# Reordering of the two layer-norm, transpose and split phases across the vector, scalar, GpSimd and tensor engines

A Trainium2 kernel in raw Bass, reviewed for correctness before it was run.

## The reference

~~~python
import math
import jax, jax.numpy as jnp
from jax import lax
import numpy as np
D_MODEL = 2048
BATCH = 1
SEQ = 256
DEPTH = 1
MIX_WIDTH = D_MODEL
HGRN_WIDTH = MIX_WIDTH // 2
HGRN_DK = 128
HGRN_HEADS = HGRN_WIDTH // HGRN_DK
HGRN_DV = HGRN_WIDTH // HGRN_HEADS
FOURIER_WIDTH = MIX_WIDTH - HGRN_WIDTH
FOURIER_GROUPS = 4
FOURIER_GDIM = FOURIER_WIDTH // FOURIER_GROUPS
CHUNK = 64
D_FF = int(math.ceil((8 * D_MODEL / 3) / 256) * 256)
PROJ_WIDTH = 5 * HGRN_WIDTH + FOURIER_WIDTH
DEEPNORM_ALPHA = (2.0 * DEPTH) ** 0.25
DEEPNORM_BETA = (8.0 * DEPTH) ** -0.25
LN_EPS = 1e-5
RMS_EPS = 1e-6
kernel_name = "hgrn2_fourier_hybrid_deepnorm_encoder"
def _layernorm(x, g, b):
    xf = x.astype(jnp.float32)
    mu = jnp.mean(xf, axis=-1, keepdims=True)
    var = jnp.mean(jnp.square(xf - mu), axis=-1, keepdims=True)
    y = (xf - mu) * lax.rsqrt(var + LN_EPS) * g.astype(jnp.float32) + b.astype(jnp.float32)
    return y.astype(x.dtype)
def _chunk_recurrence(q, k, v, logf):
    B, T, H, K = q.shape
    V = v.shape[-1]
    N = T // CHUNK
    qc = q.reshape(B, N, CHUNK, H, K)
    kc = k.reshape(B, N, CHUNK, H, K)
    vc = v.reshape(B, N, CHUNK, H, V)
    bcum = jnp.cumsum(logf.reshape(B, N, CHUNK, H, K), axis=2)
    b_last = bcum[:, :, -1:]
    q_dec = qc * jnp.exp(bcum)
    k_inv = kc * jnp.exp(-bcum)
    k_end = kc * jnp.exp(b_last - bcum)
    scores = jnp.einsum('bnthk,bnshk->bnhts', q_dec, k_inv)
    tri = jnp.tril(jnp.ones((CHUNK, CHUNK), dtype=bool))
    scores = jnp.where(tri, scores, 0.0)
    o_intra = jnp.einsum('bnhts,bnshv->bnthv', scores, vc)
    d_state = jnp.einsum('bnshk,bnshv->bnhkv', k_end, vc)
    decay = jnp.exp(b_last[:, :, 0])
    def step(S, inp):
        d, ds = inp
        return d[..., None] * S + ds, S
    S0 = jnp.zeros((B, H, K, V), dtype=q.dtype)
    _, S_prev = lax.scan(step, S0, (jnp.moveaxis(decay, 1, 0), jnp.moveaxis(d_state, 1, 0)))
    S_prev = jnp.moveaxis(S_prev, 0, 1)
    o_inter = jnp.einsum('bnthk,bnhkv->bnthv', q_dec, S_prev)
    return (o_intra + o_inter).reshape(B, T, H, V)
def _forget(z, lb):
    f = lb + (1.0 - lb) * jax.nn.sigmoid(z.astype(jnp.float32))
    return jnp.log(f), 1.0 - f
def _hgrn2_group(q_raw, i_raw, zf, zb, g_raw, lb_f, lb_b, g_norm):
    B, T, _ = q_raw.shape
    shp_k = (B, T, HGRN_HEADS, HGRN_DK)
    shp_v = (B, T, HGRN_HEADS, HGRN_DV)
    q = jax.nn.silu(q_raw.astype(jnp.float32)).reshape(shp_k)
    v = i_raw.astype(jnp.float32).reshape(shp_v)
    logf_f, k_f = _forget(zf, lb_f)
    logf_b, k_b = _forget(zb, lb_b)
    o_fwd = _chunk_recurrence(q, k_f.reshape(shp_k), v, logf_f.reshape(shp_k))
    flip = lambda a: jnp.flip(a, axis=1)
    o_bwd = flip(_chunk_recurrence(flip(q), flip(k_b.reshape(shp_k)), flip(v), flip(logf_b.reshape(shp_k))))
    o = o_fwd + o_bwd
    o = o * lax.rsqrt(jnp.mean(jnp.square(o), axis=-1, keepdims=True) + RMS_EPS) * g_norm.astype(jnp.float32)
    o = o * jax.nn.silu(g_raw.astype(jnp.float32)).reshape(shp_v)
    return o.reshape(B, T, HGRN_WIDTH).astype(q_raw.dtype)
def _fourier_group(u):
    B, T, _ = u.shape
    ug = u.astype(jnp.float32).reshape(B, T, FOURIER_GROUPS, FOURIER_GDIM)
    y = jnp.real(jnp.fft.fft2(ug, axes=(1, 3), norm='ortho'))
    return y.reshape(B, T, FOURIER_WIDTH).astype(u.dtype)
def setup_inputs(seed: int = 0) -> dict:
    key = jax.random.key(seed)
    ks = jax.random.split(key, 16)
    f32 = jnp.float32
    x = jax.random.normal(ks[0], (BATCH, SEQ, D_MODEL), f32)
    ln_emb_g = 1.0 + 0.02 * jax.random.normal(ks[1], (D_MODEL,), f32)
    ln_emb_b = 0.02 * jax.random.normal(ks[2], (D_MODEL,), f32)
    w_in = jax.random.normal(ks[3], (DEPTH, D_MODEL, PROJ_WIDTH), f32) * D_MODEL ** -0.5
    lb_fwd_logits = 0.5 * jax.random.normal(ks[4], (DEPTH + 1, HGRN_WIDTH), f32)
    lb_bwd_logits = 0.5 * jax.random.normal(ks[5], (DEPTH + 1, HGRN_WIDTH), f32)
    g_norm = 1.0 + 0.02 * jax.random.normal(ks[6], (DEPTH, HGRN_DV), f32)
    w_out = jax.random.normal(ks[7], (DEPTH, MIX_WIDTH, D_MODEL), f32) * (MIX_WIDTH ** -0.5 * DEEPNORM_BETA)
    ln1_g = 1.0 + 0.02 * jax.random.normal(ks[8], (DEPTH, D_MODEL), f32)
    ln1_b = 0.02 * jax.random.normal(ks[9], (DEPTH, D_MODEL), f32)
    w_gate = jax.random.normal(ks[10], (DEPTH, D_MODEL, D_FF), f32) * D_MODEL ** -0.5
    w_up = jax.random.normal(ks[11], (DEPTH, D_MODEL, D_FF), f32) * D_MODEL ** -0.5
    w_down = jax.random.normal(ks[12], (DEPTH, D_FF, D_MODEL), f32) * (D_FF ** -0.5 * DEEPNORM_BETA)
    ln2_g = 1.0 + 0.02 * jax.random.normal(ks[13], (DEPTH, D_MODEL), f32)
    ln2_b = 0.02 * jax.random.normal(ks[14], (DEPTH, D_MODEL), f32)
    return {"x": x, "ln_emb_g": ln_emb_g, "ln_emb_b": ln_emb_b, "w_in": w_in,
            "lb_fwd_logits": lb_fwd_logits, "lb_bwd_logits": lb_bwd_logits, "g_norm": g_norm,
            "w_out": w_out, "ln1_g": ln1_g, "ln1_b": ln1_b, "w_gate": w_gate, "w_up": w_up,
            "w_down": w_down, "ln2_g": ln2_g, "ln2_b": ln2_b}
def reference(x, ln_emb_g, ln_emb_b, w_in, lb_fwd_logits, lb_bwd_logits, g_norm,
              w_out, ln1_g, ln1_b, w_gate, w_up, w_down, ln2_g, ln2_b):
    lb_fwd_all = jnp.cumsum(jax.nn.softmax(lb_fwd_logits.astype(jnp.float32), axis=0), axis=0)
    lb_bwd_all = jnp.cumsum(jax.nn.softmax(lb_bwd_logits.astype(jnp.float32), axis=0), axis=0)
    h = _layernorm(x, ln_emb_g, ln_emb_b)
    W = HGRN_WIDTH
    for l in range(DEPTH):
        u = h @ w_in[l]
        q_raw = u[..., 0 * W:1 * W]
        i_raw = u[..., 1 * W:2 * W]
        zf = u[..., 2 * W:3 * W]
        zb = u[..., 3 * W:4 * W]
        g_raw = u[..., 4 * W:5 * W]
        u_four = u[..., 5 * W:5 * W + FOURIER_WIDTH]
        o_hgrn = _hgrn2_group(q_raw, i_raw, zf, zb, g_raw, lb_fwd_all[l], lb_bwd_all[l], g_norm[l])
        o_four = _fourier_group(u_four)
        mix = jnp.concatenate([o_hgrn, o_four], axis=-1) @ w_out[l]
        h = _layernorm(DEEPNORM_ALPHA * h + mix, ln1_g[l], ln1_b[l])
        ffn = (jax.nn.silu(h @ w_gate[l]) * (h @ w_up[l])) @ w_down[l]
        h = _layernorm(DEEPNORM_ALPHA * h + ffn, ln2_g[l], ln2_b[l])
    return h
_drawn_inputs = setup_inputs
def setup_inputs(seed=0):
    import zlib
    import numpy as np
    out = dict(_drawn_inputs(seed))
    spreads = {}
    factors = {'lb_fwd_logits': 8.0,
     'lb_bwd_logits': 8.0,
     'g_norm': 8.0,
     'ln1_g': 2.746,
     'ln1_b': 2.669,
     'ln2_g': 2.774,
     'ln2_b': 2.788}
    for name, (base, spread) in spreads.items():
        noise = np.random.default_rng([zlib.crc32(name.encode()), seed]).standard_normal(out[name].shape)
        drawn = base * np.exp(spread * noise) if base else spread * noise
        out[name] = __import__('jax').numpy.asarray(drawn.astype(out[name].dtype))
    for name, factor in factors.items():
        out[name] = (out[name] * factor).astype(out[name].dtype)
    return out
~~~

## The kernel before

This version passed the check below.

Parts that the change does not touch are left out, as marked.

~~~python
import math
from contextlib import ExitStack
import concourse.bass as bass
from concourse import mybir
F32 = mybir.dt.float32
F32R = mybir.dt.float32r
U32 = mybir.dt.uint32
ALU = mybir.AluOpType
ACT = mybir.ActivationFunctionType
P = 128
T = 256
TT = T // P
D = 2048
KC = D // P
NB = 512
HEADS = 8
CH = 64
NCH = T // CH
FF = int(math.ceil((8 * D / 3) / 256) * 256)
FC = FF // P
GLU = FF // NB
RING = 4
SLOTS = KC // 2
DOWN_SLOTS = FC // 2
# ... lines 25 to 28 left out
ALPHA = 2.0 ** 0.25
LN_EPS = 1e-5
RMS_EPS = 1e-6
MIX_ORDER = [8, 10, 12, 0, 2, 14, 4, 6]
STATS = 6
VEC_ROWS = 96
SBUF_START = 16 * 1024 + 512
SBUF_END = 224 * 1024
def build(nc, A):
    with ExitStack() as ctx:
# ... lines 39 to 45 left out
        def sem(name):
            return ctx.enter_context(nc.semaphore(name))
# ... lines 48 to 112 left out
        acc = [ctx.enter_context(nc.psum_tensor(f"acc{i}", [P, TT, NB], F32)) for i in range(2)]
        bank = ctx.enter_context(nc.psum_tensor("bank", [P, 4, NB], F32))
# ... lines 115 to 186 left out
        def _(sp):
            for q in range(4):
                sp.dma_start(rows[:, :, q * NB:(q + 1) * NB],
                             x_rows[:, :, q * NB:(q + 1) * NB]).then_inc(x_landed[q], 16)
            def load_pair(head_pair, n0, first):
# ... lines 192 to 205 left out
            with sp.Fori(2, 5) as i:
                load_pair(i * (2 * P) - 2 * P, i * (2 * SLOTS) - 2 * SLOTS, False)
            for b in range(8, OUT0):
                col = 5 * 1024 + (b - 8) * NB if b < 10 else 4 * 1024 + (b - 10) * NB
                for s in range(SLOTS):
                    load(win_cols[s, :, :, col:col + NB], s % RING, b * SLOTS + s - RING + 1)
            with sp.Fori(1, D // NB + 1) as i:
                col = i * NB - NB
                for s in range(SLOTS):
                    load(wout_cols[MIX_ORDER[s] // 2, :, :, bass.ds(col, NB)], s % RING,
                         i * SLOTS + ((OUT0 - 1) * SLOTS + s - RING + 1))
            with sp.Fori(0, GLU) as i:
                col = sp.snap(i * NB)
                for which, cols in enumerate((wgate_cols, wup_cols)):
                    for s in range(SLOTS):
                        load(cols[s, :, :, bass.ds(col, NB)], s % RING,
                             i * (2 * SLOTS) + ((GLU0 + which) * SLOTS + s - RING + 1))
            with sp.Fori(0, D // NB // 2) as i:
                col = sp.snap(i * (2 * NB))
# ... lines 225 to 229 left out
            for q in range(4):
                for m in range(TT):
                    sp.wait_ge(out_ready, q * TT + m + 1)
                    sp.dma_start(out_rows[m][:, q * NB:(q + 1) * NB],
                                 rows[:, m, q * NB:(q + 1) * NB]).then_inc(out_landed, 16)
            sp.wait_ge(out_landed, 16 * 4 * TT)
        @block.gpsimd
        def _(pool):
            steps = [0]
            def then(ins):
                steps[0] += 1
                ins.then_inc(pool_step, 1)
                pool.wait_ge(pool_step, steps[0])
            then(pool.memset(minus_half[:, :], -0.5))
            def layer_norm_rstd(i):
                pool.wait_ge(var_ready, i + 1)
                then(pool.tensor_scalar(var_eps[:, :], mean_var[:, :, 1], 1.0, LN_EPS, ALU.mult, ALU.add))
                pool.tensor_tensor(rstd[:, :], var_eps[:, :], minus_half[:, :], ALU.pow).then_inc(rstd_ready, 1)
            def xT_lows(i):
                for s in range(SLOTS):
                    pool.wait_ge(turned_ready, SLOTS * i + s + 1)
                    pool.tensor_tensor(xT_lo[:, 2 * s:2 * s + 2, :], turned[s % 2][:, :, :],
                                       xT_hi[:, 2 * s:2 * s + 2, :], ALU.subtract).then_inc(xT_lo_ready, 1)
            layer_norm_rstd(0)
            xT_lows(0)
            for h in range(HEADS):
                pool.wait_ge(ssq_ready, 2 * (h + 1))
                then(pool.tensor_scalar(rms_in[:, :], ssq[:, :], 1.0 / P, RMS_EPS, ALU.mult, ALU.add))
                pool.tensor_tensor(rms[:, :], rms_in[:, :], minus_half[:, :], ALU.pow).then_inc(rms_ready, 1)
            layer_norm_rstd(1)
            xT_lows(1)
            layer_norm_rstd(2)
        @block.scalar
        def _(act):
            vec_src = [A["ln_emb_g"], A["ln_emb_b"], A["ln1_g"][0], A["ln1_b"][0]]
            for i, a in enumerate(vec_src):
                act.dma_start(vec_rows[i * KC:(i + 1) * KC, :],
# ... lines 267 to 270 left out
            act.dma_start(ident[:, :], A["consts"][:, 0:P]).then_inc(ident_landed, 16)
            def load_gamma_beta(g, b):
                for dst, src in ((gamma, g), (beta, b)):
                    act.dma_start(dst[:, :], src.rearrange("(a d) -> a d", a=1).broadcast_to([P, D]))\
                       .then_inc(gb_landed, 16)
            def load_constants():
                act.dma_start(consts[:, :], A["consts"][:, P:]).then_inc(consts_landed, 16)
                act.dma_start(dft_raw[:, :, :], A["dft"].rearrange("(m p) n -> p m n", p=P))\
                   .then_inc(consts_landed, 16)
                act.dma_start(g_norm[:, :], A["g_norm"].broadcast_to([P, P])).then_inc(consts_landed, 16)
            def split_hi(n, r, landed, used=None):
                act.wait_ge(slot_landed[r], landed)
                if used is not None:
                    act.wait_ge(slots_done, used)
                act.activation(w_hi[r][:, :, :], raw[r][:, :, :], ACT.Copy).then_inc(hi_ready, 1)
            def split(n):
                r, turn = n % RING, n // RING
                landed = 32 * (turn + 1) if n < 64 else 32 * 16 + 16 * (turn - 15)
                split_hi(n, r, landed, n - RING + 1 if n >= RING else None)
            def norm_pair(i, s):
                act.wait_ge(rows_turned, SLOTS * i + s + 1)
                for c in range(2):
                    k = 2 * s + c
                    col = 2 * KC * i + k
                    ins = act.activation(xT_hi[:, k, :], bank[:, s % 4, c * T:(c + 1) * T], ACT.Identity,
                                         bias=vecT[:, col + KC:col + KC + 1], scale=vecT[:, col:col + 1])
                ins.then_inc(xT_hi_ready, 1)
            for b in range(OUT0 + 1):
                for s in range(SLOTS):
                    split(b * SLOTS + s)
                    if b == 0:
                        if s == 0:
                            act.wait_ge(vec_ready, 1)
                        norm_pair(0, s)
                        if s == 0:
                            load_gamma_beta(A["ln_emb_g"], A["ln_emb_b"])
                        if s == 1:
                            load_constants()
                    if (b, s) == (1, 0):
                        act.wait_ge(lb_shifted, 1)
                        act.activation(lb_exp[:, :, :, :], lb_exp[:, :, :, :], ACT.Exp).then_inc(lb_exped, 1)
                    if (b, s) == (2, 0):
                        act.wait_ge(consts_landed, 48)
                        act.activation(dft_hi[:, :, :], dft_raw[:, :, :], ACT.Copy).then_inc(dft_hi_ready, 1)
                    if b < 9 and b % 2 == 1 and s == 3:
                        p = b // 2
                        act.wait_ge(slots_done, b * SLOTS)
                        if p:
                            act.wait_ge(z_turned, p)
                        act.activation(tok_z[:, :, :], acc[0][:, :, :], ACT.Sigmoid).then_inc(acc_read[0], 1)
                    if b < 9 and b % 2 == 1 and s in (6, 7):
                        p, d = b // 2, s - 6
                        act.wait_ge(z_turned, p + 1)
# ... lines 324 to 333 left out
                    if 2 <= b < 10 and b % 2 == 0 and s == 3:
                        p = b // 2 - 1
                        act.wait_ge(slots_done, b * SLOTS)
                        if p:
                            act.wait_ge(q_turned, p)
# ... lines 339 to 359 left out
                    if (b, s) in ((9, 3), (10, 6)):
                        i = b - 9
                        act.wait_ge(slots_done, b * SLOTS)
                        if i:
                            act.wait_ge(four1_done, 2)
# ... lines 365 to 378 left out
                    if (b, s) in ((11, 3), (12, 2)):
                        i = b - 11
                        act.wait_ge(slots_done, b * SLOTS)
                        if i:
                            act.wait_ge(gated_turned, 1)
                        else:
                            act.wait_ge(z_turned, 4)
                        act.activation(tok_z[:, :, :], acc[i][:, :, :], ACT.Sigmoid).then_inc(sig_ready, 1)
                    if (b, s) in ((12, 1), (12, 6)):
                        i = (0, 1)[s == 6]
                        act.wait_ge(gated_turned, i + 1)
                        for c in range(2):
                            k = 4 * i + 2 * c
                            act.activation(mix_hi[:, k:k + 2, :].rearrange("p c t -> p (c t)"),
                                           bank[:, 2 + c, :], ACT.Copy).then_inc(mix_hi_ready, 1)
            act.wait_ge(four2_done, 4)
            load_gamma_beta(A["ln1_g"][0], A["ln1_b"][0])
            for n in range((OUT0 + 1) * SLOTS, GLU0 * SLOTS):
                split(n)
            for n in range(GLU0 * SLOTS, (GLU0 + 2) * SLOTS):
                split(n)
                s = n - GLU0 * SLOTS
                if 2 <= s < 10:
                    norm_pair(1, s - 2)
                if s == SLOTS + 3:
                    act.wait_ge(slots_done, (GLU0 + 1) * SLOTS)
                    act.activation(silu[:, :, :], acc[0][:, :, :], ACT.Silu).then_inc(acc_read[0], 1)
            def act_columns(j, c):
                act.activation(act_hi[:, bass.ds(4 * j + 2 * c, 2), :].rearrange("p c t -> p (c t)"),
                               bank[:, c, :], ACT.Copy).then_inc(act_hi_ready, 1)
            with act.Fori(1, GLU) as j:
                for s in range(2 * SLOTS):
                    n = GLU0 * SLOTS + s
                    split_hi(n, s % RING, j * 64 + (16 * 16 + 16 * (n // RING + 1)), j * (2 * SLOTS) + (n - RING + 1))
                    if s in (5, 6):
                        act.wait_ge(act_turned, j)
                        act_columns(j - 1, s - 5)
                    if s == SLOTS + 3:
                        act.wait_ge(slots_done, j * (2 * SLOTS) + (GLU0 + 1) * SLOTS)
                        act.wait_ge(act_turned, j)
                        act.activation(silu[:, :, :], acc[0][:, :, :], ACT.Silu).then_inc(acc_read[0], 1)
            for n in range(DOWN_N0, DOWN_N0 + 4 * DOWN_SLOTS):
                split(n)
                if n == DOWN_N0:
                    act.wait_ge(act_turned, GLU)
                    act_columns(GLU - 1, 0)
                    act_columns(GLU - 1, 1)
                    act.wait_ge(residual_done, 16)
                    load_gamma_beta(A["ln2_g"][0], A["ln2_b"][0])
        @block.vector
        def _(dve):
            steps = [0]
            def then(ins):
                steps[0] += 1
                ins.then_inc(dve_step, 1)
                dve.wait_ge(dve_step, steps[0])
            def split(n, r=None):
                r = n % RING if r is None else r
                dve.wait_ge(hi_ready, n + 1)
                dve.tensor_tensor(w_lo[r][:, :, :], raw[r][:, :, :], w_hi[r][:, :, :],
                                  ALU.subtract).then_inc(lo_ready, 1)
            def row_stats(q, m):
                return dve.bn_stats(stats[:, m, q, :], rows[:, m, q * NB:(q + 1) * NB])
            def finish_stats():
                dve.bn_aggr(mean_var[:, 0, :], stats[:, 0, :, :].rearrange("p q s -> p (q s)"))
                dve.bn_aggr(mean_var[:, 1, :], stats[:, 1, :, :].rearrange("p q s -> p (q s)")).then_inc(var_ready, 1)
            def normalise(i):
                dve.wait_ge(rstd_ready, i + 1)
                for q in range(4):
                    for m in range(TT):
                        part = rows[:, m, q * NB:(q + 1) * NB]
                        ins = dve.tensor_scalar(part, part, mean_var[:, m, 0:1], rstd[:, m:m + 1],
                                                ALU.subtract, ALU.mult)
                    ins.then_inc(normed, 1)
            def norm_pair(i, s):
                dve.wait_ge(xT_hi_ready, SLOTS * i + s + 1)
                if SLOTS * i + s >= 2:
                    dve.wait_ge(xT_lo_ready, SLOTS * i + s - 1)
                for c in range(2):
                    col = 2 * KC * i + 2 * s + c
                    ins = dve.tensor_scalar(turned[s % 2][:, c, :], bank[:, s % 4, c * T:(c + 1) * T],
                                            vecT[:, col:col + 1], vecT[:, col + KC:col + KC + 1],
                                            ALU.mult, ALU.add)
                ins.then_inc(turned_ready, 1)
            def residual(i, m, q):
                cols = slice(q * NB, (q + 1) * NB)
                part = rows[:, m, cols]
                then(dve.scalar_tensor_tensor(part, part, ALPHA, gamma[:, cols], ALU.mult, ALU.mult))
                dve.scalar_tensor_tensor(part, beta[:, cols], ALPHA, part, ALU.mult, ALU.add)\
                   .then_inc(residual_done, 1)
            def add_block(b, q, i):
                a = b % 2
                dve.wait_ge(residual_done, 8 * (i + 1))
                part = rows[:, :, q * NB:(q + 1) * NB]
                ins = dve.tensor_tensor(part, part, acc[a][:, :, :], ALU.add).then_inc(acc_read[a], 1)
                dve.wait_ge(acc_read[a], b // 2 + 1)
                row_stats(q, 0)
                return row_stats(q, 1)
            for i in range(2):
                dve.memset(f[i][:, :, :, 0:1], 0.0)
                dve.memset(f[i][:, :, :, T + 1:T + 2], 0.0)
            dve.memset(heads_in[:, :, :], 0.0)
            dve.memset(scoresT[:, :, :, :], 0.0)
            for q in range(4):
                dve.wait_ge(x_landed[q], 16)
                for m in range(TT):
                    ins = row_stats(q, m)
                if q == 1:
                    dve.wait_ge(vec_turned, 1)
                    dve.tensor_copy(vecT[:, :], bank[:, 3, 0:VEC_ROWS]).then_inc(vec_ready, 1)
            then(ins)
            finish_stats()
            normalise(0)
            dve.wait_ge(vec_ready, 1)
            logits = vecT[:, 4 * KC:VEC_ROWS].rearrange("p (d l h) -> p d l h", d=2, l=2)
            def shift_logits():
                then(dve.tensor_tensor(lb_max[:, :, :], logits[:, :, 0, :], logits[:, :, 1, :], ALU.max))
                dve.tensor_tensor(lb_exp[:, :, 0, :], logits[:, :, 0, :], lb_max[:, :, :], ALU.subtract)
                dve.tensor_tensor(lb_exp[:, :, 1, :], logits[:, :, 1, :], lb_max[:, :, :],
                                  ALU.subtract).then_inc(lb_shifted, 1)
            def lower_bounds():
                dve.wait_ge(lb_exped, 1)
                then(dve.tensor_tensor(lb_sum[:, :, :], lb_exp[:, :, 0, :], lb_exp[:, :, 1, :], ALU.add))
                then(dve.reciprocal(lb_sum[:, :, :], lb_sum[:, :, :]))
                then(dve.tensor_tensor(lb[:, :, :], lb_exp[:, :, 0, :], lb_sum[:, :, :], ALU.mult))
                dve.tensor_scalar(one_minus_lb[:, :, :], lb[:, :, :], -1.0, 1.0, ALU.mult, ALU.add)\
                   .then_inc(lb_ready, 1)
            def head_factors(h):
                p, e = h // 2, h % 2
                F = f[p % 2]
# ... lines 509 to 513 left out
                if h >= 2:
                    dve.wait_ge(out_done, h - 1)
                dve.tensor_scalar(k_end[:, :, :], F[:, :, e, 1:T + 1], -1.0, 1.0, ALU.mult, ALU.add)
                dve.tensor_copy(heads_in[:, 0, 0:T:CH], F[:, 0, e, 1:T + 1:CH])
                then(dve.tensor_copy(heads_in[:, 1, CH - 1:T:CH], F[:, 1, e, CH:T + 1:CH]))
                dve.memset(F[:, 0, e, 1:T + 1:CH], 0.0)
                then(dve.memset(F[:, 1, e, CH:T + 1:CH], 0.0))
                dve.tensor_tensor_scan(q_inv[:, 0, :], F[:, 0, e, 1:T + 1], heads_in[:, 0, :], 0.0,
                                       ALU.mult, ALU.add)
                dve.tensor_tensor_scan(q_inv[:, 1, ::-1], F[:, 1, e, T:0:-1], heads_in[:, 1, ::-1], 0.0,
                                       ALU.mult, ALU.add)
                dve.tensor_tensor_scan(qd[:, 0, ::-1], F[:, 0, e, T + 1:1:-1], last_ones[:, ::-1], 0.0,
                                       ALU.mult, ALU.add)
                then(dve.tensor_tensor_scan(qd[:, 1, :], F[:, 1, e, 0:T], first_ones, 0.0,
                                            ALU.mult, ALU.add))
            def head_operands(h):
                p, e = h // 2, h % 2
                qd = q_dec[h % 2]
                dve.tensor_tensor(k_end[:, :, :], k_end[:, :, :], qd[:, :, :], ALU.mult)
                dve.tensor_copy(decay[h % 2][:, 0, :], q_inv[:, 0, CH - 1:T:CH])
                dve.tensor_copy(decay[h % 2][:, 1, :], q_inv[:, 1, 0:T:CH])
                dve.reciprocal(inv_decay[:, 0, :], q_inv[:, 0, CH - 1:T:CH])
                then(dve.reciprocal(inv_decay[:, 1, :], q_inv[:, 1, 0:T:CH]))
                for d in range(2):
                    ins = dve.tensor_tensor(qd[:, d, :], q_inv[:, d, :], qT[p % 2][:, e, :], ALU.mult)
                then(ins)
                for d in range(2):
                    ins = dve.tensor_tensor(q_inv[:, d, :].rearrange("p (c t) -> p c t", t=CH),
                                            qd[:, d, :].rearrange("p (c t) -> p c t", t=CH),
                                            inv_decay[:, d, :].rearrange("p (c a) -> p c a", a=1)
                                            .broadcast_to([P, NCH, CH]), ALU.mult)
                ins.then_inc(head_ready, 1)
            def head_scores(h):
                dve.wait_ge(scores_done, h + 1)
                if h:
                    dve.wait_ge(out_done, h)
                then(dve.copy_predicated(scoresT[:, :, :, :].rearrange("p d m t -> p (d m t)"),
                                         causal.rearrange("p d m t -> p (d m t)"), bank[:, 2, :]))
                dve.tensor_tensor(scores_sum[:, :, :], scoresT[:, 0, :, :], scoresT[:, 1, :, :],
                                  ALU.add).then_inc(scores_ready, 1)
            def head_states(h):
# ... lines 555 to 557 left out
                for d in range(2):
                    then(dve.tensor_copy(state[:, d, 0, :], dstate(d, 0 if d == 0 else 3)))
                    for j in range(1, 3):
                        c = j if d == 0 else 3 - j
                        ins = dve.scalar_tensor_tensor(state[:, d, j, :], state[:, d, j - 1, :],
                                                       decay[h % 2][:, d, c:c + 1], dstate(d, c),
                                                       ALU.mult, ALU.add)
                        if j == 1 or d == 0:
                            then(ins)
                ins.then_inc(states_ready, 1)
            def head_out(h):
                dve.wait_ge(rms_ready, h + 1)
                for m in range(TT):
                    ins = dve.scalar_tensor_tensor(o_heads[:, m, h * P:(h + 1) * P], bank[:, 3, m * P:(m + 1) * P],
                                                   rms[:, m:m + 1], g_norm[:, :], ALU.mult, ALU.mult)
                ins.then_inc(o_ready, 1)
            for b in range(OUT0 + 1):
                for s in range(SLOTS):
                    split(b * SLOTS + s)
                    if b == 0:
                        norm_pair(0, s)
                    if (b, s) == (0, 7):
                        shift_logits()
                    if (b, s) == (1, 4):
                        lower_bounds()
                    if b == 1:
                        if s == 0:
                            dve.wait_ge(gb_landed, 32)
                            dve.wait_ge(rows_turned, SLOTS)
                        residual(0, s // 4, s % 4)
                    if b == 2 and s == 0:
                        dve.wait_ge(dft_hi_ready, 1)
                        dve.tensor_tensor(dft_lo[:, :, :], dft_raw[:, :, :], dft_hi[:, :, :],
                                          ALU.subtract).then_inc(dft_ready, 1)
                    if 2 <= b < 10 and b % 2 == 0 and s == 4:
                        p = b // 2 - 1
                        dve.wait_ge(qv_read, 2 * (p + 1))
                        dve.tensor_tensor(tok_q[:, :, :], tok_q[:, :, :], acc[1][:, :, 0:2 * P],
                                          ALU.mult).then_inc(acc_read[1], 1)
                    if 2 <= b < 10 and b % 2 == 0 and s == 7:
                        p = b // 2 - 1
# ... lines 599 to 612 left out
                    if (b, s) in ((9, 4), (10, 7)):
                        i = b - 9
                        dve.wait_ge(u_hi_ready, i + 1)
                        dve.tensor_tensor(u_lo[:, :, :], acc[i][:, :, :], u_hi[:, :, :],
                                          ALU.subtract).then_inc(acc_read[i], 1)
                    if (b, s) in ((9, 7), (10, 6), (11, 5), (12, 3)):
                        g = b - 9
                        dve.wait_ge(dftT_hi_ready, 2 * (g + 1))
                        dve.tensor_tensor(dftT_lo[:, :, 0:T], bank[:, 0:2, 0:T], dftT_hi[:, :, 0:T], ALU.subtract)
                        dve.scalar_tensor_tensor(dftT_lo[:, :, T:2 * T], bank[:, 0:2, T:2 * T], -1.0,
                                                 dftT_hi[:, :, T:2 * T], ALU.mult, ALU.subtract)\
                           .then_inc(dftT_ready, 1)
                    if (b, s) in ((10, 3), (11, 1), (12, 0), (12, 5)):
                        g = ((10, 3), (11, 1), (12, 0), (12, 5)).index((b, s))
                        dve.wait_ge(mix_hi_ready, (1, 2, 3, 6)[g])
                        dve.tensor_tensor(mix_lo[:, 8 + 2 * g:10 + 2 * g, :].rearrange("p c t -> p (c t)"),
                                          bank[:, 0, :],
                                          mix_hi[:, 8 + 2 * g:10 + 2 * g, :].rearrange("p c t -> p (c t)"),
                                          ALU.subtract).then_inc(mix_ready, 1)
                    if (b, s) in ((11, 4), (12, 3)):
                        i = b - 11
                        dve.wait_ge(sig_ready, i + 1)
                        dve.tensor_tensor(tok_z[:, :, :], tok_z[:, :, :], acc[i][:, :, :],
                                          ALU.mult).then_inc(acc_read[i], 1)
                        dve.wait_ge(acc_read[i], 6)
                        dve.wait_ge(o_ready, 4 * (i + 1))
                    if (b, s) in ((11, 5), (12, 4)):
                        i = b - 11
                        dve.tensor_tensor(tok_z[:, :, :], tok_z[:, :, :], o_heads[:, :, i * NB:(i + 1) * NB],
                                          ALU.mult).then_inc(gated, 1)
                    if (b, s) in ((12, 1), (12, 6)):
                        i = (0, 1)[s == 6]
                        for c in range(2):
                            k = 4 * i + 2 * c
                            dve.wait_ge(mix_hi_ready, (4, 7)[i] + c)
                            dve.tensor_tensor(mix_lo[:, k:k + 2, :].rearrange("p c t -> p (c t)"),
                                              bank[:, 2 + c, :],
                                              mix_hi[:, k:k + 2, :].rearrange("p c t -> p (c t)"),
                                              ALU.subtract).then_inc(mix_ready, 1)
            for n in range((OUT0 + 1) * SLOTS, GLU0 * SLOTS):
                split(n)
                if n % SLOTS == 3:
                    b = n // SLOTS - 1
                    dve.wait_ge(slots_done, (b + 1) * SLOTS)
                    add_block(b, b - OUT0, 0)
            for n in range(GLU0 * SLOTS, (GLU0 + 2) * SLOTS):
                split(n)
                s = n - GLU0 * SLOTS
                if s == 2:
                    dve.wait_ge(slots_done, GLU0 * SLOTS)
                    then(add_block(GLU0 - 1, 3, 0))
                    finish_stats()
                    normalise(1)
                if 2 <= s < 10:
                    norm_pair(1, s - 2)
                if s >= 10:
                    if s == 10:
                        dve.wait_ge(gb_landed, 64)
                        dve.wait_ge(rows_turned, 2 * SLOTS)
                    for i in ((0,), (1,), (2,), (3,), (4, 5), (6, 7))[s - 10]:
                        residual(1, i // 4, i % 4)
            def glu(j):
                dve.wait_ge(acc_read[0], j + (GLU0 // 2 + 1))
                dve.wait_ge(slots_done, j * (2 * SLOTS) + (GLU0 + 2) * SLOTS)
                dve.tensor_tensor(silu[:, :, :], silu[:, :, :], acc[1][:, :, :], ALU.mult).then_inc(acc_read[1], 1)
            def act_columns(j, c):
                cols = act_hi[:, bass.ds(4 * j + 2 * c, 2), :].rearrange("p c t -> p (c t)")
                low = act_lo[:, bass.ds(4 * j + 2 * c, 2), :].rearrange("p c t -> p (c t)")
                dve.wait_ge(act_hi_ready, 2 * j + c + 1)
                dve.tensor_tensor(low, bank[:, c, :], cols, ALU.subtract).then_inc(act_ready, 1)
            with dve.Fori(1, GLU) as j:
                for s in range(2 * SLOTS):
                    split(j * (2 * SLOTS) + (GLU0 * SLOTS + s), s % RING)
                    if s == 3:
                        glu(j - 1)
                    if s in (5, 6):
                        act_columns(j - 1, s - 5)
            split(DOWN_N0)
            glu(GLU - 1)
            act_columns(GLU - 1, 0)
            act_columns(GLU - 1, 1)
            for n in range(1, 4 * DOWN_SLOTS):
                split(DOWN_N0 + n)
                if n > DOWN_SLOTS and n % DOWN_SLOTS == 3:
                    b = n // DOWN_SLOTS - 1
                    dve.wait_ge(slots_done, DOWN_N0 + (b + 1) * DOWN_SLOTS)
                    add_block(DOWN0 + b, b, 1)
            dve.wait_ge(slots_done, DOWN_N0 + 4 * DOWN_SLOTS)
            then(add_block(DOWN0 + 3, 3, 1))
            finish_stats()
            dve.wait_ge(gb_landed, 96)
            dve.wait_ge(rstd_ready, 3)
            for q in range(4):
                cols = slice(q * NB, (q + 1) * NB)
                for m in range(TT):
                    part = rows[:, m, cols]
                    ins = dve.scalar_tensor_tensor(part, part, mean_var[:, m, 0:1], gamma[:, cols],
                                                   ALU.subtract, ALU.mult)
                then(ins)
                for m in range(TT):
                    part = rows[:, m, cols]
                    dve.scalar_tensor_tensor(part, part, rstd[:, m:m + 1], beta[:, cols],
                                             ALU.mult, ALU.add).then_inc(out_ready, 1)
        @block.tensor
        def _(pe):
            def slot(n, r, a, left_hi, left_lo, k0, first, last):
                pe.wait_ge(lo_ready, n + 1)
                for c in range(2):
                    k = k0 + c
                    for m in range(TT):
                        out = acc[a][:, m, :]
                        hi, lo = left_hi[:, k, m * P:(m + 1) * P], left_lo[:, k, m * P:(m + 1) * P]
                        pe.matmul(out, hi, w_hi[r][:, c, :], start=(first and c == 0), stop=False)
                        pe.matmul(out, hi, w_lo[r][:, c, :], start=False, stop=False)
                        ins = pe.matmul(out, lo, w_hi[r][:, c, :], start=False, stop=(last and c == 1))
                ins.then_inc(slots_done, 1)
            def turn_rows(i, s):
                if i == 0 and s == 3:
                    pe.wait_ge(vec_ready, 1)
                pe.wait_ge(normed, 4 * i + s // 2 + 1)
                if s >= 4:
                    pe.wait_ge(xT_lo_ready, SLOTS * i + s - 3)
                for c in range(2):
                    k = 2 * s + c
                    for m in range(TT):
                        ins = pe.transpose(bank[:, s % 4, c * T + m * P:c * T + (m + 1) * P],
                                           rows[:, m, k * P:(k + 1) * P], ident[:, :])
                ins.then_inc(rows_turned, 1)
            def turn(b, cols, source, done):
                for t in range(2):
                    for m in range(TT):
                        ins = pe.transpose(bank[:, b, t * T + m * P:t * T + (m + 1) * P],
                                           source[:, m, cols + t * P:cols + (t + 1) * P], ident[:, :])
                if done is not None:
                    ins.then_inc(done, 1)
            def head_scores(h):
                p, e = h // 2, h % 2
# ... lines 750 to 763 left out
            def head_dstates(h):
# ... lines 765 to 767 left out
                for d, c in ((0, 0), (0, 1), (0, 2), (1, 3), (1, 2), (1, 1)):
                    part = slice(CH * (c % 2), CH * (c % 2) + CH)
                    ins = pe.matmul(dstate(d, c), k_rows[part, d, c // 2, :],
                                    v[p % 2][part, c // 2, e * P:(e + 1) * P], start=True, stop=True)
                ins.then_inc(dstate_done, 1)
            def head_out(h):
# ... lines 774 to 796 left out
            def fourier_channels(g):
                pe.wait_ge(dftT_ready, g + 1)
                for ct in range(2):
                    out = bank[:, 0, ct * T:(ct + 1) * T]
                    for i in range(4):
                        part, gt = i // 2, i % 2
                        cols = slice(part * T + ct * P, part * T + (ct + 1) * P)
                        mov = slice(part * T, (part + 1) * T)
# ... lines 805 to 809 left out
            pe.wait_ge(ident_landed, 16)
            pe.transpose(bank[:, 3, 0:VEC_ROWS], vec_rows[:, :], ident[0:VEC_ROWS, 0:VEC_ROWS]).then_inc(vec_turned, 1)
            for s in range(4):
                turn_rows(0, s)
            for b in range(OUT0):
                if b >= 2:
                    pe.wait_ge(acc_read[b % 2], b // 2)
                for s in range(SLOTS):
                    if b == 0:
                        pe.wait_ge(xT_lo_ready, s + 1)
                    slot(b * SLOTS + s, s % RING, b % 2, xT_hi, xT_lo, 2 * s, s == 0, s == SLOTS - 1)
                    if b == 0 and s < 4:
                        turn_rows(0, s + 4)
                    if b < 9 and b % 2 == 1 and s == 3:
# ... lines 824 to 827 left out
                        else:
                            pe.wait_ge(xT_lo_ready, SLOTS)
                        turn(0, 0, tok_z, None)
                        turn(1, 2 * P, tok_z, z_turned)
# ... lines 832 to 885 left out
            for b in (GLU0, GLU0 + 1):
                pe.wait_ge(acc_read[b % 2], b // 2)
                for s in range(SLOTS):
                    if b == GLU0:
                        pe.wait_ge(xT_lo_ready, SLOTS + s + 1)
                    slot(b * SLOTS + s, s % RING, b % 2, xT_hi, xT_lo, 2 * s, s == 0, s == SLOTS - 1)
                    if b == GLU0 and s < 4:
                        turn_rows(1, s + 4)
            def turn_act(j):
                pe.wait_ge(acc_read[1], j + (GLU0 // 2 + 1))
                turn(0, 0, silu, None)
                turn(1, 2 * P, silu, act_turned)
            with pe.Fori(1, GLU) as j:
                for a in range(2):
                    pe.wait_ge(acc_read[a], j + GLU0 // 2)
                    for s in range(SLOTS):
                        slot(j * (2 * SLOTS) + ((GLU0 + a) * SLOTS + s), s % RING, a, xT_hi, xT_lo, 2 * s,
# ... lines 903 to 915 left out
def kernel(**inputs):
# ... lines 917 to 920 left out
    first = np.tile((t % CH == 0).astype(np.float32), (P, 1))
    last = np.tile((t % CH == CH - 1).astype(np.float32), (P, 1))
# ... lines 923 to 933 left out
    for name, a in arrays.items():
        A[name] = nc.dram_tensor(f"in_{name}", a.shape, mybir.dt.from_np(a.dtype), kind="ExternalInput").ap()
        feeds[f"in_{name}"] = a
    A["out"] = nc.dram_tensor("out_x", (1, T, D), F32, kind="ExternalOutput").ap()
# ... lines 938 to 941 left out
~~~

## The change

The change shortens the critical path from a finished layer norm to the first matmul that uses its transposed, hi/lo-split activations. Normalisation now runs one column quarter at a time, interleaved with the weight splits and the per-pair scale-and-shift. The vector engine computes the low part of the first pair itself, and GpSimd handles pairs 1 to 7. The tensor engine reuses a transpose bank as soon as the vector engine has read it, and residual work follows each split of the second GLU block.

~~~diff
--- before.py
+++ after.py
@@ -245,9 +245,9 @@
                 pool.wait_ge(var_ready, i + 1)
                 then(pool.tensor_scalar(var_eps[:, :], mean_var[:, :, 1], 1.0, LN_EPS, ALU.mult, ALU.add))
                 pool.tensor_tensor(rstd[:, :], var_eps[:, :], minus_half[:, :], ALU.pow).then_inc(rstd_ready, 1)
             def xT_lows(i):
-                for s in range(SLOTS):
+                for s in range(1, SLOTS):
                     pool.wait_ge(turned_ready, SLOTS * i + s + 1)
                     pool.tensor_tensor(xT_lo[:, 2 * s:2 * s + 2, :], turned[s % 2][:, :, :],
                                        xT_hi[:, 2 * s:2 * s + 2, :], ALU.subtract).then_inc(xT_lo_ready, 1)
             layer_norm_rstd(0)
@@ -294,19 +294,22 @@
                     col = 2 * KC * i + k
                     ins = act.activation(xT_hi[:, k, :], bank[:, s % 4, c * T:(c + 1) * T], ACT.Identity,
                                          bias=vecT[:, col + KC:col + KC + 1], scale=vecT[:, col:col + 1])
                 ins.then_inc(xT_hi_ready, 1)
-            for b in range(OUT0 + 1):
+            split(0)
+            split(1)
+            act.wait_ge(vec_ready, 1)
+            norm_pair(0, 0)
+            norm_pair(0, 1)
+            load_gamma_beta(A["ln_emb_g"], A["ln_emb_b"])
+            for s in range(2, SLOTS):
+                norm_pair(0, s)
+                split(s)
+                if s == 2:
+                    load_constants()
+            for b in range(1, OUT0 + 1):
                 for s in range(SLOTS):
                     split(b * SLOTS + s)
-                    if b == 0:
-                        if s == 0:
-                            act.wait_ge(vec_ready, 1)
-                        norm_pair(0, s)
-                        if s == 0:
-                            load_gamma_beta(A["ln_emb_g"], A["ln_emb_b"])
-                        if s == 1:
-                            load_constants()
                     if (b, s) == (1, 0):
                         act.wait_ge(lb_shifted, 1)
                         act.activation(lb_exp[:, :, :, :], lb_exp[:, :, :, :], ACT.Exp).then_inc(lb_exped, 1)
                     if (b, s) == (2, 0):
@@ -397,10 +400,13 @@
                 split(n)
             for n in range(GLU0 * SLOTS, (GLU0 + 2) * SLOTS):
                 split(n)
                 s = n - GLU0 * SLOTS
-                if 2 <= s < 10:
-                    norm_pair(1, s - 2)
+                if s == 3:
+                    for pair in range(4):
+                        norm_pair(1, pair)
+                if 4 <= s < SLOTS:
+                    norm_pair(1, s)
                 if s == SLOTS + 3:
                     act.wait_ge(slots_done, (GLU0 + 1) * SLOTS)
                     act.activation(silu[:, :, :], acc[0][:, :, :], ACT.Silu).then_inc(acc_read[0], 1)
             def act_columns(j, c):
@@ -441,16 +447,14 @@
                 return dve.bn_stats(stats[:, m, q, :], rows[:, m, q * NB:(q + 1) * NB])
             def finish_stats():
                 dve.bn_aggr(mean_var[:, 0, :], stats[:, 0, :, :].rearrange("p q s -> p (q s)"))
                 dve.bn_aggr(mean_var[:, 1, :], stats[:, 1, :, :].rearrange("p q s -> p (q s)")).then_inc(var_ready, 1)
-            def normalise(i):
-                dve.wait_ge(rstd_ready, i + 1)
-                for q in range(4):
-                    for m in range(TT):
-                        part = rows[:, m, q * NB:(q + 1) * NB]
-                        ins = dve.tensor_scalar(part, part, mean_var[:, m, 0:1], rstd[:, m:m + 1],
-                                                ALU.subtract, ALU.mult)
-                    ins.then_inc(normed, 1)
+            def normalise(q):
+                for m in range(TT):
+                    part = rows[:, m, q * NB:(q + 1) * NB]
+                    ins = dve.tensor_scalar(part, part, mean_var[:, m, 0:1], rstd[:, m:m + 1],
+                                            ALU.subtract, ALU.mult)
+                ins.then_inc(normed, 1)
             def norm_pair(i, s):
                 dve.wait_ge(xT_hi_ready, SLOTS * i + s + 1)
                 if SLOTS * i + s >= 2:
                     dve.wait_ge(xT_lo_ready, SLOTS * i + s - 1)
@@ -459,8 +463,12 @@
                     ins = dve.tensor_scalar(turned[s % 2][:, c, :], bank[:, s % 4, c * T:(c + 1) * T],
                                             vecT[:, col:col + 1], vecT[:, col + KC:col + KC + 1],
                                             ALU.mult, ALU.add)
                 ins.then_inc(turned_ready, 1)
+                if s == 0:
+                    dve.wait_ge(turned_ready, SLOTS * i + 1)
+                    dve.tensor_tensor(xT_lo[:, 0:2, :], turned[0][:, :, :], xT_hi[:, 0:2, :],
+                                      ALU.subtract).then_inc(xT_lo_ready, 1)
             def residual(i, m, q):
                 cols = slice(q * NB, (q + 1) * NB)
                 part = rows[:, m, cols]
                 then(dve.scalar_tensor_tensor(part, part, ALPHA, gamma[:, cols], ALU.mult, ALU.mult))
@@ -482,15 +490,27 @@
             for q in range(4):
                 dve.wait_ge(x_landed[q], 16)
                 for m in range(TT):
                     ins = row_stats(q, m)
-                if q == 1:
-                    dve.wait_ge(vec_turned, 1)
-                    dve.tensor_copy(vecT[:, :], bank[:, 3, 0:VEC_ROWS]).then_inc(vec_ready, 1)
             then(ins)
             finish_stats()
+            dve.wait_ge(vec_turned, 1)
+            dve.tensor_copy(vecT[:, :], bank[:, 3, 0:VEC_ROWS]).then_inc(vec_ready, 1)
+            dve.wait_ge(rstd_ready, 1)
             normalise(0)
+            normalise(1)
             dve.wait_ge(vec_ready, 1)
+            split(0)
+            norm_pair(0, 0)
+            norm_pair(0, 1)
+            split(1)
+            normalise(2)
+            norm_pair(0, 2)
+            split(2)
+            normalise(3)
+            for s in range(3, SLOTS):
+                norm_pair(0, s)
+                split(s)
             logits = vecT[:, 4 * KC:VEC_ROWS].rearrange("p (d l h) -> p d l h", d=2, l=2)
             def shift_logits():
                 then(dve.tensor_tensor(lb_max[:, :, :], logits[:, :, 0, :], logits[:, :, 1, :], ALU.max))
                 dve.tensor_tensor(lb_exp[:, :, 0, :], logits[:, :, 0, :], lb_max[:, :, :], ALU.subtract)
@@ -570,15 +590,12 @@
                 for m in range(TT):
                     ins = dve.scalar_tensor_tensor(o_heads[:, m, h * P:(h + 1) * P], bank[:, 3, m * P:(m + 1) * P],
                                                    rms[:, m:m + 1], g_norm[:, :], ALU.mult, ALU.mult)
                 ins.then_inc(o_ready, 1)
-            for b in range(OUT0 + 1):
+            shift_logits()
+            for b in range(1, OUT0 + 1):
                 for s in range(SLOTS):
                     split(b * SLOTS + s)
-                    if b == 0:
-                        norm_pair(0, s)
-                    if (b, s) == (0, 7):
-                        shift_logits()
                     if (b, s) == (1, 4):
                         lower_bounds()
                     if b == 1:
                         if s == 0:
@@ -654,24 +671,31 @@
                 if n % SLOTS == 3:
                     b = n // SLOTS - 1
                     dve.wait_ge(slots_done, (b + 1) * SLOTS)
                     add_block(b, b - OUT0, 0)
-            for n in range(GLU0 * SLOTS, (GLU0 + 2) * SLOTS):
-                split(n)
-                s = n - GLU0 * SLOTS
-                if s == 2:
-                    dve.wait_ge(slots_done, GLU0 * SLOTS)
-                    then(add_block(GLU0 - 1, 3, 0))
-                    finish_stats()
-                    normalise(1)
-                if 2 <= s < 10:
-                    norm_pair(1, s - 2)
-                if s >= 10:
-                    if s == 10:
-                        dve.wait_ge(gb_landed, 64)
-                        dve.wait_ge(rows_turned, 2 * SLOTS)
-                    for i in ((0,), (1,), (2,), (3,), (4, 5), (6, 7))[s - 10]:
-                        residual(1, i // 4, i % 4)
+            for s in range(3):
+                split(GLU0 * SLOTS + s)
+            dve.wait_ge(slots_done, GLU0 * SLOTS)
+            then(add_block(GLU0 - 1, 3, 0))
+            finish_stats()
+            dve.wait_ge(rstd_ready, 2)
+            normalise(0)
+            normalise(1)
+            norm_pair(1, 0)
+            norm_pair(1, 1)
+            normalise(2)
+            split(GLU0 * SLOTS + 3)
+            norm_pair(1, 2)
+            normalise(3)
+            norm_pair(1, 3)
+            for s in range(4, SLOTS):
+                split(GLU0 * SLOTS + s)
+                norm_pair(1, s)
+            dve.wait_ge(gb_landed, 64)
+            dve.wait_ge(rows_turned, 2 * SLOTS)
+            for s in range(SLOTS):
+                split((GLU0 + 1) * SLOTS + s)
+                residual(1, s // 4, s % 4)
             def glu(j):
                 dve.wait_ge(acc_read[0], j + (GLU0 // 2 + 1))
                 dve.wait_ge(slots_done, j * (2 * SLOTS) + (GLU0 + 2) * SLOTS)
                 dve.tensor_tensor(silu[:, :, :], silu[:, :, :], acc[1][:, :, :], ALU.mult).then_inc(acc_read[1], 1)
@@ -730,9 +754,9 @@
                 if i == 0 and s == 3:
                     pe.wait_ge(vec_ready, 1)
                 pe.wait_ge(normed, 4 * i + s // 2 + 1)
                 if s >= 4:
-                    pe.wait_ge(xT_lo_ready, SLOTS * i + s - 3)
+                    pe.wait_ge(turned_ready, SLOTS * i + s - 3)
                 for c in range(2):
                     k = 2 * s + c
                     for m in range(TT):
                         ins = pe.transpose(bank[:, s % 4, c * T + m * P:c * T + (m + 1) * P],
~~~

## The check

The check is the build for the chip, then a run in the instruction-level simulator with its race detector on. The run must end, and the outputs must be finite and agree with the reference within bounds. The ways it can end:

A. it passes
B. a data race: two accesses to the same memory (SBUF, PSUM or DRAM) that nothing orders, a PSUM bank conflict among them
C. a semaphore race: a wait that different increments can meet, or an increment or clear that is not ordered with a wait and can change what the wait sees
D. deadlock or hang: instructions wait on each other for ever, whether the build finds the cycle, the simulator stops, or the run times out
E. NaN or inf turns up in an output or on the way
F. wrong values: finite, but they differ from the reference by more than the check allows
G. a read of memory that was never written or still holds another tile's data, or an access out of bounds
H. the build refuses the kernel: no space, an operand or instruction that the hardware rules do not allow, or a check of the builder such as low-precision accumulation
I. the chip stops the program with an error

## The review, before the run

**`xT_lo_ready`, now incremented by two engines.** This place deserves the least trust. Per layer norm, DVE adds one in `norm_pair` when `s == 0`, and GpSimd adds seven from `for s in range(1, SLOTS)`. The total stays 8 per norm, so the PE waits `s + 1` and `SLOTS + s + 1` keep their values.
- Increment 1 precedes increment 2. GpSimd's pair 1 waits `turned_ready >= 2`, which comes from DVE's `norm_pair(0, 1)`, issued after the DVE subtract. This needs in-order completion on DVE. `finish_stats` already relies on the same property, since only its second `bn_aggr` signals.
- Increment 9 (DVE) follows increment 8 (GpSimd). PE waited for 8 before slot 7, and DVE waits `slots_done >= GLU0 * SLOTS` before the second norm.
- Increment 10 waits for `turned_ready >= 10`, which DVE issues after increment 9.

**`turned` buffers.** The DVE subtract reads `turned[0]` after `dve.wait_ge(turned_ready, SLOTS * i + 1)`, so the same-engine read after write is closed. Pair 2 overwrites `turned[0]` after `xT_lo_ready >= 1` (or 9), DVE's own increment. Pair 3 overwrites `turned[1]` after 2 (or 10), which is GpSimd's pair 1. Pairs 0 and 1 of the second norm wait for 7 and 8, the last GpSimd reads of the first norm.

**Transpose banks.** `turn_rows` for `s >= 4` now waits `turned_ready >= SLOTS * i + s - 3`. That is DVE's `norm_pair(i, s - 4)`, the last reader of `bank[:, s % 4]`. DVE itself waited for `xT_hi_ready`, so ScalarE's read of that bank is covered too. GpSimd never reads the bank, so dropping the wait on it is sound. Bank 3's vector table is still protected by `vec_ready` at `s == 3`.

**First norm, deadlock trace.**
- Two `normalise` calls give `normed` 2, enough for `turn_rows(0, 0..3)`. ScalarE's pairs 0 to 3 need only those.
- PE after slot 0 needs `normed >= 3`; `normalise(2)` follows `split(1)`, which needs only `hi_ready >= 2` from ScalarE's opening splits.
- `normed >= 4` is needed after slot 2. `normalise(3)` follows `split(2)`, whose hi half follows ScalarE's pair 2.
- For s from 4 to 7, pair s needs `turn_rows(0, s)` after slot s−4, and `split(s)` needs `slots_done >= s - 3`. Slot 3 needs lo 4 and `xT_lo_ready` 4, both available before pair 7. No cycle is left.

**Second norm, with G = `GLU0 * SLOTS`.**
- ScalarE splits G+3 before pairs 0 to 3; that split needs `slots_done >= G`, already reached.
- DVE raises `normed` to 6 before its pair 0, to 7 before `split(G+3)` and to 8 before pair 3.
- PE's slot G needs lo G+1 and `xT_lo_ready` 9, both available. `split(G+4)` needs `slots_done >= G+1`. The chain advances.

**Split order.** DVE's sequence is 0 to 7, then 8 onward, then G..G+2, G+3, G+4..G+7, G+8..G+15. ScalarE emits in the same order. `hi_ready` and `lo_ready` therefore keep their meaning, and `w_lo` reuse still follows ScalarE's `slots_done` wait.

**Rows.** The residual reads columns written by `normalise` and read by transposes. It follows `rows_turned >= 2 * SLOTS` and `gb_landed >= 64`. Eight residuals run, so `residual_done` reaches 16.

**Statistics.** Each group of `normalise` calls follows the `rstd_ready` wait, which orders `mean_var` and `rstd`. `vecT` is read on DVE after its `vec_ready` wait and on ScalarE after its own.

**Operands and numerics.** The moved subtract has the same operands and shapes `[P, 2, T]`, and `w_lo` is already formed by a DVE subtract. The arithmetic is otherwise unchanged.

**DMA.** `load_gamma_beta` and `load_constants` are issued later than before, and their visible consumers still wait on the landing semaphores. The block-0 branches visible in the loops all have replacements; parts not shown are unchanged.

Chances: A 0.88, B 0.03, C 0.04, D 0.02, E 0.005, F 0.01, G 0.005, H 0.005, I 0.005.

Forecast: A

## The result

The version passed the check.

## Which parts matter

Each of these was run through the same check:

- the change without its part at lines 445 to 452 (from `def normalise(i):`) of the kernel before: deadlocked ("DeadlockException: Deadlock detected! / simulate(): machine quiescent with 27 timeline(s) still parked — deadlock: /   core 0 I-1021: parked on SemWait { wait: SyncWait { sync_type: semaphore, id: 129, ant_name: Some("turned_ready"), wait_mode: sem_ge_imm, wait_value: Some(2), wait_reg: None }, receive_overhead_ns: 35 }")
- the change without its part at lines 463 to 493 (from `def residual(i, m, q):`) of the kernel before: failed with a data race ("RaceCondition: Single-core race (core 0) / READ(mean_var_65) without proper synchronization with prior op WRITE(mean_var_65) which is DVE instruction #16, but this READ is only synchronized with DVE instructions through #15. / Prior Instruction I-2172 : DVE BNStatsAggregate wait:S[dve_step]>=1 out=[dt.float32@mean_var_65_set:[[4, 128], [1, 2]]] in=[dt.float32@stats_66_set:[[48, 128], [1, 24]]] ")
- the change without its part at lines 658 to 734 (from `for n in range(GLU0 * SLOTS, (GLU0 + 2) * SLOTS):`) of the kernel before: failed with a data race ("RaceCondition: Single-core race (core 0) / READ(mean_var_65) without proper synchronization with prior op WRITE(mean_var_65) which is DVE instruction #464, but this READ is only synchronized with DVE instructions through #463. / Prior Instruction I-2980 : DVE BNStatsAggregate wait:S[dve_step]>=102 out=[dt.float32@mean_var_65_set:[[4, 128], [1, 2]]] in=[dt.float32@stats_66_set:[[48, 128], [1, 24]]] ")

## Why

The change passes because each wait it moved still stands before the read it guards, and the shared counts still add up. The left-out runs decide the normalise path. The rest comes from reading the code.

**Statistics before `normalise`.** The old `normalise(i)` held `dve.wait_ge(rstd_ready, i + 1)`. The new one takes a quarter number and has no wait, so each norm's group of calls follows one: `dve.wait_ge(rstd_ready, 1)` and `dve.wait_ge(rstd_ready, 2)`. That wait orders DVE's own `bn_aggr` writes as well: the second of them raises `var_ready`, GpSimd waits for it, and GpSimd then raises `rstd_ready`.

Restoring the old first call site leaves `finish_stats()` directly followed by the new `normalise(0)`. That run raced on `mean_var_65`. Six memsets, eight `bn_stats` and the `vecT` copy make 15 DVE instructions, so the first `bn_aggr` is #16, the write in the message; `then(ins)` covers only through #15. Restoring the second norm's loop gave the same race: the write is #464, and the read was ordered only through #463.

**Meaning of the argument.** With the old body and the new calls, the run deadlocked.
- On DVE, `normalise(1)` comes before `norm_pair(0, 0)` and `norm_pair(0, 1)`.
- On GpSimd, `xT_lows(0)` comes before `layer_norm_rstd(1)`.
- The old body reads 1 as a norm number, so DVE waits for `rstd_ready >= 2`, which only `layer_norm_rstd(1)` supplies.
- GpSimd, still in pair 1 of `xT_lows(0)`, waits for `turned_ready >= 2`, which only `norm_pair(0, 1)` supplies.

The tool prints the `turned_ready` wait with value 2. The DVE side is read from the code.

**Two producers of `xT_lo_ready`.** DVE adds one and `for s in range(1, SLOTS)` adds seven, so a norm still adds eight. GpSimd's pair 1 waits for `turned_ready` 2 or 10, which DVE raises after the pair-0 subtract, so the first count of each norm belongs to pair 0. Keeping `range(SLOTS)` on GpSimd would give nine per norm and let later PE waits pass before their own pair is written (not run).

**`turned[0]` on DVE.** `dve.wait_ge(turned_ready, SLOTS * i + 1)` orders the `tensor_scalar` writes before the subtract. Without it this would be an unordered same-engine read after write, the kind the two race runs show being reported (not run here).

**Transpose banks.** `pe.wait_ge(turned_ready, SLOTS * i + s - 3)` waits for DVE's read of the bank from four pairs back. DVE had first waited for `xT_hi_ready`, so ScalarE's read is covered. GpSimd reads only SBUF.

**Progress.** Before the first slot `normed` reaches 2, which pairs 0 to 3 need. `turn_rows(0, 4)` needs 3, and `normalise(2)` follows `split(1)`. `turn_rows(0, 6)` needs 4, and `normalise(3)` follows `split(2)`. The second norm runs 6, 7, 8 before the matching transposes.

**Not settled.** Each left-out part bundles several edits and shows only its first fault. The race runs also lacked other pieces, such as the pair-0 subtract in the first of them, whose effect is not seen. The new PE wait was never tested alone, and no run measures speed.

## On a chip

The first count of `xT_lo_ready` relies on DVE finishing the pair-0 subtract before the pair-1 `tensor_scalar` that raises `turned_ready`, with no wait on the subtract between them. The Trainium skill's page "TensorE: Matmul & The Clock Gate" calls the DVE queue strict FIFO, which supports the order of issue but does not say when each write has landed, and nothing shown ran the kernel on a chip. Whether the new order is faster there is open too, on nothing shown.

## The review in hindsight

The forecast was right. The step that mattered most is short: "Each group of `normalise` calls follows the `rstd_ready` wait, which orders `mean_var` and `rstd`." Both race runs fail where that wait is missing, and on `mean_var`, the buffer that sentence names first.

The deadlock trace also held. It took the real argument of each wait, such as `normed >= 3` after slot 0 and `normed >= 4` after slot 2, and matched each to a `normalise(q)` call by its place in DVE's order. The run without the new definition deadlocked through `rstd_ready`, so it does not test these `normed` counts.

The review gave `xT_lo_ready` the least trust and closed it by counting one plus seven and ordering the first increment. No run tests that place alone, so the pass agrees with the argument without isolating it. The review did name the assumption it needs, in-order completion on DVE, and pointed to `finish_stats` as existing code that relies on it. No real flaw shows.

## What to carry to other kernels

When a wait moves out of a helper into its callers, check every call site, because the wait may also order the engine's own earlier writes through another engine. When a helper's argument changes meaning, re-read each wait value computed from it: an index of 1 taken as a norm number deadlocked here. The Trainium skill's page "VectorE: DVE Perf Modes" says program order alone does not make a same-engine read after write safe, and two runs above failed on exactly such a read.
